# A change to a kernel

A Trainium2 kernel in raw Bass. Each change is traced through the code before it is run; then its result is given, and at the end why.

## The inputs

From the reference program:

~~~python
D_MODEL = 1024
BATCH = 1
SEQ = 256
DEPTH = 2
CHUNK = 64
Q_BLOCK = 128
N_A_LAYERS = DEPTH // 2
N_B_LAYERS = DEPTH - N_A_LAYERS
DIFF_HEADS = 8
DIFF_HEAD_DIM = D_MODEL // (2 * DIFF_HEADS)
DIFF_V_DIM = 2 * DIFF_HEAD_DIM
SB_HEADS = 16
SB_HEAD_DIM = D_MODEL // SB_HEADS
PEER_HEADS = 8
PEER_N_KEYS = 128
PEER_N_EXPERTS = PEER_N_KEYS * PEER_N_KEYS
PEER_TOPK = 16
PEER_QUERY_DIM = 128
PEER_HALF = PEER_QUERY_DIM // 2
PEER_TOKEN_BLOCK = 128
ROPE_THETA = 10000.0
LN_EPS = 1e-5
RMS_EPS = 1e-5
DEEPNORM_ALPHA = (2.0 * DEPTH) ** 0.25
DEEPNORM_BETA = (8.0 * DEPTH) ** -0.25
DEPTH_2 = 4
N_MIXERS = 3
D_FF = 4 * D_MODEL
RMS_EPS_2 = 1e-6
N_BUCKETS = 32
MAX_DISTANCE = 128
N_BIAS_HEADS = 16
A_HEADS = 16
A_HEAD_DIM = 64
IDX_HEADS = 8
IDX_DIM = 64
TOPK_MAX = 256
A_IN = A_HEADS * A_HEAD_DIM + 2 * A_HEAD_DIM + IDX_HEADS * IDX_DIM + IDX_DIM + IDX_HEADS
B_HEADS = 16
B_KV_HEADS = 4
B_HEAD_DIM = 64
WINDOW = 128
B_IN = (B_HEADS + 2 * B_KV_HEADS) * B_HEAD_DIM
def setup_inputs(seed=0):
    out = dict(first_inputs(seed))
    for name, value in second_inputs(seed + 1).items():
        if name != "x":
            out[name + "_2"] = value
    return out
def setup_inputs(seed=0):
    import zlib
    import numpy as np
    out = dict(_drawn_inputs(seed))
    spreads = {}
    factors = {'a_q_gain_2': 8.0,
     'a_k_gain_2': 8.0,
     'b_q_gain_2': 8.0,
     'b_k_gain_2': 8.0,
     'c_q_a_gain_2': 8.0,
     'c_kv_a_gain_2': 8.0,
     'c_q_gain_2': 8.0,
     'c_k_gain_2': 8.0}
    for name, (base, spread) in spreads.items():
        noise = np.random.default_rng([zlib.crc32(name.encode()), seed]).standard_normal(out[name].shape)
        drawn = base * np.exp(spread * noise) if base else spread * noise
        out[name] = __import__('jax').numpy.asarray(drawn.astype(out[name].dtype))
    for name, factor in factors.items():
        out[name] = (out[name] * factor).astype(out[name].dtype)
    return out
~~~

## The kernel

This version passes the check below. Parts that the changes do not touch are left out, as marked.

~~~python
import math
from contextlib import ExitStack
import numpy as np
import concourse.bass as bass
from concourse import mybir
F32 = mybir.dt.float32
F32R = mybir.dt.float32r
U32 = mybir.dt.uint32
I32 = mybir.dt.int32
ALU = mybir.AluOpType
ACT = mybir.ActivationFunctionType
AX = mybir.AxisListType
P = 128
T = 256
NT = T // P
# ... lines 16 to 22 left out
HD = 64
HEADS = 16
# ... lines 25 to 27 left out
KV_HEADS = 4
Q_RANK, KV_RANK, NOPE, ROPE, QK = 256, 128, 64, 32, 96
WINDOW = 128
CLOCK_BRIDGE_START = 2
MASKS = 8
# ... lines 33 to 51 left out
PIECES = 2 * FF // PIECE_FF
# ... lines 53 to 82 left out
        at, width = CONST_COLS[name]
# ... lines 84 to 114 left out
class Counter:
    def __init__(self, sem):
        self.sem, self.total = sem, 0
    def plan(self, n=1):
        before = self.total
        self.total += n
        return before
class Group:
    def __init__(self, bank, filled, freed):
        self.bank, self.filled, self.freed, self.free = bank, filled, freed, freed - 1
class Chunk:
    pass
def build(nc, A, out):
    es = ExitStack()
    with es:
# ... lines 130 to 137 left out
        def sem(name):
            return es.enter_context(nc.semaphore(name))
# ... lines 140 to 144 left out
        qT = heads_arena[:, 0:HEADS * T].rearrange("p (b t) -> p b t", t=T)
        kT = heads_arena[:, HEADS * T:2 * HEADS * T].rearrange("p (b t) -> p b t", t=T)
# ... lines 147 to 165 left out
        neg_logits, probs, probsT = three(0), three(1), three(2)
# ... lines 167 to 182 left out
        kdup = y[:, :, 2 * D:2 * D + 2 * KV_HEADS * HD]
# ... lines 184 to 214 left out
        psum = [es.enter_context(nc.psum_tensor(f"psum{b}", [P, BANK], F32)) for b in range(8)]
# ... lines 216 to 220 left out
        bias_rows = nc.dram_tensor("bias_rows", (HEADS, 384), F32, kind="Internal").ap()
# ... lines 222 to 237 left out
        psum_filled = [sem(f"psum_filled{b}") for b in range(8)]
        psum_freed = [sem(f"psum_freed{b}") for b in range(8)]
# ... lines 240 to 245 left out
        keys_loaded = sem("keys_loaded")
        stored = sem("stored")
        x_ready = Counter(sem("x_ready"))
        in_ready = Counter(sem("in_ready"))
        normed = Counter(sem("normed"))
# ... lines 251 to 256 stand in the diff
        root_asked = Counter(sem("root_asked"))
        root_given = sem("root_given")
        squares_summed = Counter(sem("squares_summed"))
        lambda_asked = sem("lambda_asked")
        lambda_given = sem("lambda_given")
        probs_ready = Counter(sem("probs_ready"))
        unit_done = Counter(sem("unit_done"))
        mask_ready = Counter(sem("mask_ready"))
        sel_ready = Counter(sem("sel_ready"))
        sink_asked = Counter(sem("sink_asked"))
        sink_given = Counter(sem("sink_given"))
        relu_used = Counter(sem("relu_used"))
        stick_log_ready = Counter(sem("stick_log_ready"))
        stick_sp_ready = Counter(sem("stick_sp_ready"))
        stick_w_ready = Counter(sem("stick_w_ready"))
        stick_e_ready = Counter(sem("stick_e_ready"))
        stick_a_ready = Counter(sem("stick_a_ready"))
        angle_ready = sem("angle_ready")
        sine_ready = sem("sine_ready")
        gate_asked = Counter(sem("gate_asked"))
        gate_given = Counter(sem("gate_given"))
        routed = Counter(sem("routed"))
        dotted = Counter(sem("dotted"))
        gelu_given = Counter(sem("gelu_given"))
        added = Counter(sem("added"))
        value_mixed = Counter(sem("value_mixed"))
        weights_ready = Counter(sem("weights_ready"))
        diagonal_ready = Counter(sem("diagonal_ready"))
        raw_landed = [Counter(sem(f"raw_landed{s}")) for s in range(SPLIT_SLOTS)]
        high_ready = Counter(sem("high_ready"))
        low_ready = Counter(sem("low_ready"))
        piece_used = Counter(sem("piece_used"))
        x_high = Counter(sem("x_high"))
        x_low = Counter(sem("x_low"))
        hidden_squared = Counter(sem("hidden_squared"))
        hidden_high = Counter(sem("hidden_high"))
        hidden_low = Counter(sem("hidden_low"))
        fills, frees = [0] * 8, [0] * 8
        slot_uses, slot_release = [0] * SLOTS, [None] * SLOTS
        turn = [0]
        def group(bank, times=1, fill=True):
            g = Group(bank, fills[bank] + 1, frees[bank] + 1)
            fills[bank] += times if fill else 0
            frees[bank] += times
            return g
        def chunk(src, rows, width, slot=None):
            c = Chunk()
            c.slot = turn[0] % SLOTS if slot is None else slot
            turn[0] = c.slot + 1
# ... lines 306 to 314 left out
        class Projection:
            def __init__(self, pieces, slot=None, by_tile=False):
# ... lines 317 to 326 left out
                self.blocks = [block + (group(b % 8),) for b, block in enumerate(todo)]
                for c in self.chunks:
                    c.after = slot_release[c.slot]
                    g = [b for b in self.blocks if b[0] is c][-1][-1]
                    slot_release[c.slot] = (psum_filled[g.bank], g.filled)
# ... lines 332 to 334 left out
        class ProjectionT:
            def __init__(self, pieces):
                self.chunks = [chunk(*piece) for piece in pieces]
                self.groups = []
            def plan_tile(self, t):
                self.groups.append([group(4 * (1 - t) + n) for n in range(len(self.chunks))])
                for c, g in zip(self.chunks, self.groups[t]):
                    slot_release[c.slot] = (psum_filled[g.bank], g.filled)
        class TileProjection:
            def __init__(self, pieces, slots, banks):
                self.chunks = [chunk(*piece, slot) for piece, slot in zip(pieces, slots)]
                self.at = [sum(c.width for c in self.chunks[:n]) for n in range(len(self.chunks))]
                self.banks, self.turn = banks, 0
            def plan(self, t, *which):
                blocks = []
                for n in which:
                    c = self.chunks[n]
                    for c0 in range(0, c.width, BANK):
                        blocks.append((c, c0, self.at[n] + c0, min(BANK, c.width - c0), t, group(self.banks[self.turn % len(self.banks)])))
                        self.turn += 1
                    g = blocks[-1][-1]
                    slot_release[c.slot] = (psum_filled[g.bank], g.filled)
                return blocks
        class Turn:
            def __init__(self, parts, banks=tuple(range(8))):
                self.groups = [(srcs, dst, group(banks[n % len(banks)])) for n, (srcs, dst) in enumerate(parts)]
                self.last = self.groups[-1][2]
# ... lines 362 to 369 left out
            return parts
        class Attention:
            def __init__(self, dv):
                self.dv, self.n = dv, NT * HEADS
                self.per = BANK // dv
# ... lines 375 to 382 stand in the diff
        class Stick:
            def __init__(self):
                n = HEADS
                self.log0, self.sp0, self.w0 = stick_log_ready.plan(n), stick_sp_ready.plan(n), stick_w_ready.plan(n)
                self.e0, self.a0, self.done0 = stick_e_ready.plan(n), stick_a_ready.plan(n), unit_done.plan(n)
                self.s = [group(u % 4) for u in range(n)]
                self.t = [group(4 + u % 2) for u in range(n)]
                self.v = [[group(6 + t, fill=False) for t in range(NT)] for h in range(2)]
        class Index:
            def __init__(self, t):
                self.t, self.used0 = t, relu_used.plan(IDX_HEADS)
                self.s = [group(4 + (u + 2) % 4) for u in range(IDX_HEADS)]
        class Mlp:
            def __init__(self, up, down):
                ups = up.rearrange("(k p) (n c) -> n p k c", p=P, c=PIECE_FF)
                downs = down.rearrange("(n k p) c -> n p k c", p=P, k=PIECE_FF // P)
                half = PIECES // 2
                self.order = [("up", 0), ("up", 1)]
                for n in range(half - 2):
                    self.order += [("up", n + 2), ("down", n)]
                self.order += [("down", half - 2), ("down", half - 1)]
                self.src = [ups[n] if kind == "up" else downs[n] for kind, n in self.order]
# ... lines 405 to 409 left out
                self.squared0, self.hidden_high0, self.hidden_low0 = (c.plan(half) for c in (hidden_squared, hidden_high, hidden_low))
                self.up = [group(4 + n % 2, fill=False) for n in range(half)]
                self.down = [[group(2 * t + c, fill=False) for c in range(2)] for t in range(NT)]
# ... lines 413 to 416 left out
            def piece(self, kind, part):
                k, c = (KB, PIECE_FF) if kind == "up" else (PIECE_FF // P, D)
                return part[:, :].rearrange("p (k c) -> p k c", k=k, c=c)
        class Peer:
            def __init__(self, layer):
                self.layer = layer
                self.x_turn = [Turn(turn_to(x, xT)[0:2])]
                self.key_turn = Turn([([sub_keys[:, b + j, :] for j in range(4)], keysT[:, b:b + 4, :])
# ... lines 425 to 427 left out
                for t in range(NT):
# ... lines 429 to 431 left out
                    self.s.append([group(4 * t + b) for b in range(4)])
# ... lines 433 to 439 left out
                self.mixed = [[group(2 * t + half, fill=False) for half in range(2)] for t in range(NT)]
# ... lines 441 to 449 left out
        bias_row_group = group(5)
# ... lines 451 to 471 left out
        class Layer:
# ... lines 473 to 485 left out
            def plan_selected(self):
# ... lines 487 to 491 left out
                def key_turn(t):
                    return Turn(turn_tile(y[:, :, (HEADS + 2) * HD:(HEADS + 2 + IDX_HEADS) * HD], qT[:, KB:KB + 4, :], t, blocks=4)
                                + turn_tile(kdup, kT, t, blocks=2), (6, 7))
# ... lines 495 to 500 left out
                k0, index0 = key_turn(0), Index(0)
                self.in1[3] = p.plan(1, 3)
                q0 = Turn(turn_tile(y, qT, 0), (4, 5))
                self.in1[0] = p.plan(1, 0)
                self.key_turn, self.index = [k0, key_turn(1)], [index0, Index(1)]
                self.in1[1] = p.plan(1, 1)
                self.sel, self.mask0 = sel_ready.plan(NT), mask_ready.plan(NT * HEADS)
                self.plan_output(A["a_w_out"][self.i], (2, 3), q0, lambda: Turn(turn_tile(y, qT, 1), (4, 5)))
            def plan_window(self):
# ... lines 510 to 512 left out
                def head_turn(t):
                    return Turn(turn_tile(y, qT, t) + turn_tile(kdup, kT, t, blocks=KV_HEADS), (4, 5, 3))
# ... lines 515 to 527 left out
            def plan_latent(self):
# ... lines 529 to 535 left out
                def head_turn(t):
                    return Turn(turn_tile(y, qT, t, blocks=HEADS, width=QK) + turn_tile(k96, kT, t, blocks=HEADS, width=QK),
# ... lines 538 to 543 left out
                self.kv_up = TileProjection([(A["c_w_kv_b"][self.i].rearrange("(k p) n -> p k n", p=P), 1, 2 * D)], (2,), (3, 4, 5))
                lat0 = Turn(turn_tile(o, xT, 0, blocks=3), (6,))
                q0 = self.q_up.plan(0, 0)
                self.lat_turn = [lat0, Turn(turn_tile(o, xT, 1, blocks=3), (7,))]
                kv0 = self.kv_up.plan(0, 0)
# ... lines 549 to 561 stand in the diff
                out1 += self.out.plan(1, 1)
                self.out_blocks = [out0, out1]
                self.mlp_turn = [mlp0, Turn(turn_tile(o, xT, 1), (2, 3))]
            def plan_mlp(self):
                self.mlp = Mlp(A["w_up"][self.n], A["w_down"][self.n])
            def squares_out(self, t):
                return ln_gb[:, t, :] if self.kind == 2 else o[:, t, D:2 * D]
# ... lines 569 to 571 left out
        def heads_of(kind):
            def half(h):
                return slice(HD * (h % 2), HD * (h % 2) + HD)
            if kind == "latent":
                return (lambda h, t: qT[0:QK, h, t * P:(t + 1) * P], lambda h, nk: kT[0:QK, h, 0:nk],
                        lambda h, b: latent_v[:, b, h * HD:(h + 1) * HD])
            q = lambda h, t: qT[half(h), h // 2, t * P:(t + 1) * P]
            if kind == "diff":
                return (q, lambda h, nk: kT[half(h), h // 2, 0:nk],
                        lambda h, b: y[:, b, 2 * D + h // 2 * DIFF_V:2 * D + (h // 2 + 1) * DIFF_V])
            if kind == "selected":
                return q, lambda h, nk: kT[half(h), 0, 0:nk], lambda h, b: y[:, b, D + HD:D + 2 * HD]
            if kind == "window":
                g = HEADS // KV_HEADS
                return (q, lambda h, nk: kT[half(h), h // g, 0:nk],
# ... lines 587 to 592 stand in the diff
        @block.sync
        def _(sp):
            def load_small(name, src):
                at, width = SMALL_COLS[name]
                sp.dma_start(small[:, at:at + width], src.partition_broadcast(P)).then_inc(consts_loaded, 16)
# ... lines 598 to 602 left out
            def load_pieces(m):
                for q, (kind, _) in enumerate(m.order):
# ... lines 605 to 609 left out
                    sp.dma_start(m.piece(kind, raw_piece[n]), m.src[q]).then_inc(raw_landed[n].sem, 16)
# ... lines 611 to 645 left out
            sp.wait_ge(psum_filled[peer0.key_turn.last.bank], peer0.key_turn.last.filled)
# ... lines 647 to 654 left out
            sp.wait_ge(psum_freed[scored.bank], scored.freed)
# ... lines 656 to 658 left out
            for l in layers:
                load_weights(l.inp)
                if l.kind == 2:
# ... lines 662 to 665 left out
            for t in range(NT):
                last = layers[-1].mlp.down[t][1]
                sp.wait_ge(psum_freed[last.bank], last.freed)
# ... lines 669 to 671 left out
        def _(pe):
            def bank_free(g):
                if g.free > 0:
                    pe.wait_ge(psum_freed[g.bank], g.free)
            def copied(g):
                pe.wait_ge(psum_freed[g.bank], g.freed)
            def turns(turn, first=0, last=None):
                for srcs, dst, g in turn.groups[first:last]:
                    bank_free(g)
                    rows = dst.shape[0]
                    for j, src in enumerate(srcs):
                        n = src.shape[0]
                        mm = pe.transpose(psum[g.bank][0:rows, j * P:j * P + n], src, identity[0:n, 0:n])
                    mm.then_inc(psum_filled[g.bank], 1)
            def project(blocks, block0=0, turned=None):
                slot_chunk = None
                for n, (c, c0, _, w, t, g) in enumerate(blocks):
# ... lines 689 to 691 left out
                    bank_free(g)
                    for k in range(c.rows):
                        if n == 0 and turned and k % 4 == 0:
                            copied(turned.groups[k // 4][2])
                        mm = pe.matmul(psum[g.bank][:, 0:w], xT[:, block0 + k, t * P:(t + 1) * P],
                                       c.view[:, k, c0:c0 + w], start=(k == 0), stop=(k == c.rows - 1))
                    mm.then_inc(psum_filled[g.bank], 1)
            def project_turned(p, t):
                for c, g in zip(p.chunks, p.groups[t]):
                    pe.wait_ge(weight_loaded[c.slot], c.loaded)
                    bank_free(g)
# ... lines 703 to 706 left out
                    mm.then_inc(psum_filled[g.bank], 1)
            def turn_normed(turn, n):
                pe.wait_ge(normed.sem, n + 1)
                turns(turn)
            def turn_prepared(turn, n):
                pe.wait_ge(prepared.sem, n + 1)
                turns(turn)
                copied(turn.last)
            def attend(att, kind, first=0, last=NT * HEADS):
                q, k, v = heads_of(kind)
                for i in range(first, last + 4):
# ... lines 718 to 726 stand in the diff
                        u = i - 2
                        h, t, nk = unit(u)
                        g = att.t[u]
                        pe.wait_ge(probs_ready.sem, att.probs0 + u + 1)
                        bank_free(g)
                        for b in range(t + 1):
                            mm = pe.transpose(psum[g.bank][:, b * P:(b + 1) * P], probs[:, u % 3, b * P:(b + 1) * P], identity)
                        mm.then_inc(psum_filled[g.bank], 1)
                    if first <= i - 4 < last:
                        u = i - 4
                        h, t, nk = unit(u)
                        g = att.v[u // att.per]
                        copied(att.t[u])
                        if u % att.per == 0:
                            bank_free(g)
# ... lines 742 to 746 left out
            def stick_attend(s):
                q, k, v = heads_of("stick")
                later, ones = const_at("later"), const_at("ones")
                for i in range(HEADS + 8):
                    if i < HEADS:
                        g = s.s[i]
                        bank_free(g)
                        half = slice(HD * (i % 2), HD * (i % 2) + HD)
                        pe.matmul(psum[g.bank][:, 0:T], kT[half, i // 2, 0:P], qT[half, i // 2, :], start=True, stop=True)
                        pe.matmul(psum[g.bank][:, T:384], kT[half, i // 2, P:T], qT[half, i // 2, P:T], start=True, stop=True)\
                            .then_inc(psum_filled[g.bank], 1)
                    if i == 3:
                        keep_clock(s.v[0][0], 8)
                    if 0 <= i - 4 < HEADS:
# ... lines 761 to 763 left out
                        bank_free(g)
                        sp_ = stick_sp[:, u % 4, :]
                        pe.matmul(psum[g.bank][:, 0:P], later, sp_[:, 0:P], start=True, stop=True)
                        pe.matmul(psum[g.bank][:, P:T], later, sp_[:, P:T], start=True, stop=False)
                        pe.matmul(psum[g.bank][:, P:T], ones, sp_[:, T:384], start=False, stop=True)
                        pe.matmul(psum[g.bank][:, T:384], later, sp_[:, T:384], start=True, stop=True)\
                            .then_inc(psum_filled[g.bank], 1)
                    if 0 <= i - 8 < HEADS:
# ... lines 772 to 774 left out
                        if u % 8 == 0:
                            bank_free(g0)
                            bank_free(g1)
                        a = stick_a[:, u % 2, :]
                        at = slice(u % 8 * HD, u % 8 * HD + HD)
# ... lines 780 to 783 left out
            def peer(p, x_value):
                for t in range(NT):
                    pe.wait_ge(x_ready.sem, x_value + t + 1)
                    turns(p.x_turn[t])
                    if t == 0:
                        pe.wait_ge(keys_loaded, 32 * (p.layer + 1))
                        turns(p.key_turn)
                    copied(p.x_turn[t].last)
                    project_turned(p.q, t)
                    copied(p.key_turn.last)
                    copied(p.q.groups[t][-1])
                    for b in range(4):
# ... lines 796 to 801 left out
                        mm.then_inc(psum_filled[g.bank], 1)
# ... lines 803 to 818 left out
            def keep_clock(g, n):
                bank_free(g)
                for _ in range(n):
                    pe.matmul(psum[g.bank][:, :], identity, const[:, 0:BANK], start=True, stop=True)
            def index_scores(index):
                t = index.t
                for h, g in enumerate(index.s):
                    half = slice(HD * (h % 2), HD * (h % 2) + HD)
                    bank_free(g)
                    pe.matmul(psum[g.bank][:, 0:(t + 1) * P], qT[half, KB + h // 2, t * P:(t + 1) * P],
                              kT[half, 1, 0:(t + 1) * P], start=True, stop=True).then_inc(psum_filled[g.bank], 1)
            PARTS = ((0, 0), (0, 1), (1, 0))
            def mlp(l):
# ... lines 832 to 834 left out
                def up(n, q, i=0):
                    piece_ready(q, i)
                    g = m.up[n]
                    pe.wait_ge(psum_freed[g.bank], i + g.free)
# ... lines 839 to 847 left out
                def down_tile(n, q, t):
                    h, w = split_hidden[n % 2], [m.piece("down", part) for part in split_piece[q % SPLIT_SLOTS]]
                    first, last = n == 0, n == PIECES // 2 - 1
                    for half in range(2):
# ... lines 852 to 854 left out
                        for k in range(PIECE_FF // P):
                            for a, c in PARTS:
                                mm = pe.matmul(psum[g.bank][:, :], h[a][:, k, t * P:(t + 1) * P],
                                               w[c][:, k, half * BANK:(half + 1) * BANK],
# ... lines 859 to 885 left out
            def selected(l):
                project(l.in0[0], turned=l.x_turn[0])
                turn_normed(l.x_turn[1], l.normed0 + 1)
# ... lines 889 to 891 left out
                turn_prepared(l.key_turn[0], l.k_ready[0])
# ... lines 893 to 895 left out
                turns(l.turn[0])
                project(l.in1[0])
                turn_prepared(l.key_turn[1], l.k_ready[1])
                index_scores(l.index[1])
                project(l.in1[1])
                copied(l.turn[0].last)
            def window(l):
                project(l.in0[0], turned=l.x_turn[0])
                turn_normed(l.x_turn[1], l.normed0 + 1)
# ... lines 905 to 909 left out
                turns(l.turn[0])
                project(l.in1[1])
                copied(l.turn[0].last)
            def latent(l):
                project(l.in0, turned=l.x_turn[0])
                turn_normed(l.x_turn[1], l.normed0 + 1)
# ... lines 916 to 919 left out
                turns(l.lat_turn[1])
                project(l.kv_blocks[0], block0=2)
                copied(l.lat_turn[1].last)
                project(l.q_blocks[1])
                project(l.kv_blocks[1], block0=2)
# ... lines 925 to 930 stand in the diff
                project(l.out_blocks[0][0:1], turned=l.out_turn[0])
                pe.wait_ge(prepared.sem, l.q_ready[1] + 1)
                turns(l.turn[1])
                project(l.out_blocks[0][1:2])
                copied(l.turn[1].last)
                attend(l.att, kind, HEADS, NT * HEADS)
# ... lines 937 to 939 left out
                turn_normed(l.mlp_turn[0], l.normed0 + 2)
                project(l.out_blocks[1][1:2])
                turn_normed(l.mlp_turn[1], l.normed0 + 3)
# ... lines 943 to 948 left out
            bank_free(bias_row_group)
            pe.matmul(psum[bias_row_group.bank][0:HEADS, 0:384], rel_bias[0:N_BUCKETS, :],
                      const_at("bucket_of")[0:N_BUCKETS, :], start=True, stop=True)\
                .then_inc(psum_filled[bias_row_group.bank], 1)
# ... lines 953 to 976 left out
            for n, g in enumerate(bias_groups):
                bank_free(g)
                pe.matmul(psum[g.bank][:, :], const_at("flip"), bias_mirrored[:, 2 * n:2 * n + 2, :], start=True, stop=True)\
                    .then_inc(psum_filled[g.bank], 1)
            for l in layers:
                turn_normed(l.x_turn[0], l.normed0)
                if l.kind == 0:
                    selected(l)
                elif l.kind == 1:
                    window(l)
# ... lines 987 to 991 left out
        def _(act):
            def filled(g):
                act.wait_ge(psum_filled[g.bank], g.filled)
            def turns(turn, scales=None, first=0, last=None):
                for n, (srcs, dst, g) in enumerate(turn.groups[first:last]):
                    filled(g)
                    w = srcs[0].shape[0]
                    src = psum[g.bank][0:dst.shape[0], 0:w * len(srcs)].rearrange("p (b t) -> p b t", t=w)
                    act.activation(dst, src, ACT.Copy, scale=scales[n] if scales else 1.0).then_inc(psum_freed[g.bank], 1)
            def outputs(blocks, to):
                for _, _, at, w, t, g in blocks:
                    filled(g)
                    act.activation(to(t, at, w), psum[g.bank][:, 0:w], ACT.Copy).then_inc(psum_freed[g.bank], 1)
# ... lines 1005 to 1007 left out
            def exps(att, sink0=None, first=0, last=NT * HEADS):
                for u in range(first, last):
                    h, t, nk = unit(u)
                    act.wait_ge(psum_freed[att.s[u].bank], att.s[u].freed)
                    if u >= 3:
                        act.wait_ge(psum_filled[att.t[u - 3].bank], att.t[u - 3].filled)
# ... lines 1014 to 1040 left out
            def stick_weight(s, u):
                act.wait_ge(psum_freed[s.t[u].bank], s.t[u].freed)
                w = stick_w[:, u % 8, :]
                act.activation(w, w, ACT.Exp).then_inc(stick_e_ready.sem, 1)
            def peer(p, before, after):
                for t in range(NT):
# ... lines 1047 to 1050 left out
                    for n, g in enumerate(p.q.groups[t]):
                        filled(g)
                        act.activation(qT[:, 4 * n:4 * n + 4, t * P:(t + 1) * P], psum[g.bank][:, :].rearrange("p (b t) -> p b t", b=4),
                                       ACT.Copy).then_inc(psum_freed[g.bank], 1)
                    for b in range(4):
                        g = p.s[t][b]
                        filled(g)
                        act.activation(scores[:, t, b * BANK:(b + 1) * BANK], psum[g.bank][:, :], ACT.Copy)\
                            .then_inc(psum_freed[g.bank], 1)
# ... lines 1060 to 1096 left out
            def relus(index):
                nk = (index.t + 1) * P
                for h, g in enumerate(index.s):
# ... lines 1100 to 1102 left out
                    act.activation(relus8[:, h, 0:nk], psum[g.bank][:, 0:nk], ACT.Relu, scale=HD ** -0.5)\
                        .then_inc(psum_freed[g.bank], 1)
            def high_part(m, q, i=0):
# ... lines 1106 to 1109 left out
                elif m.split_after[q]:
                    act.wait_ge(*m.split_after[q])
                act.activation(split_piece[n][0][:, :], raw_piece[n], ACT.Copy).then_inc(high_ready.sem, 1)
            def split_input(l, t):
                for j, (_, dst, g) in enumerate(l.mlp_turn[t].groups):
                    act.wait_ge(psum_freed[g.bank], g.freed)
                    act.activation(split_x[0][:, 4 * j:4 * j + 4, t * P:(t + 1) * P], dst, ACT.Copy).then_inc(x_high.sem, 1)
            def mlp(l):
                m = l.mlp
                def hidden_high_part(n, i=0):
# ... lines 1120 to 1123 left out
                    act.activation(h, psum[g.bank][:, :], ACT.Relu).then_inc(psum_freed[g.bank], 1)
                    act.wait_ge(psum_freed[g.bank], i + g.freed)
# ... lines 1126 to 1151 left out
            filled(bias_row_group)
            act.activation(scratch[0:HEADS, 0:384], psum[bias_row_group.bank][0:HEADS, 0:384], ACT.Copy)\
                .then_inc(psum_freed[bias_row_group.bank], 1)
# ... lines 1155 to 1168 left out
            root(ln_roots[2], 1)
            peer(peer1, ln_roots[2], ln_roots[3])
            def mirrored_back(first, last):
                for n in range(first, last):
                    g = bias_groups[n]
# ... lines 1174 to 1179 stand in the diff
                for n in range(2):
                    outputs(l.in0[n], to_y)
                root(l.root["q0"], HEADS)
                for n in range(2, 4):
# ... lines 1184 to 1196 stand in the diff
                root(l.root["q1"], HEADS)
                turns(l.out_turn[0])
                turns(l.turn[1])
            def window(l):
                for n in range(2):
                    outputs(l.in0[n], to_y)
                root(l.root["q0"], HEADS)
                outputs(l.in0[2], to_y)
# ... lines 1205 to 1217 stand in the diff
                outputs(l.in1, lambda t, at, w: o[:, t, at:at + w])
                root(l.root["l1"], 2)
                def queries(t):
                    outputs(l.q_blocks[t], to_y)
                    for b in l.q_blocks[t]:
                        act.wait_ge(psum_freed[b[-1].bank], b[-1].freed)
                    act.activation(qT[:, :, t * P:t * P + QK], y[:, t, 0:HEADS * QK].rearrange("p (h d) -> p h d", d=QK),
                                   ACT.Square).then_inc(heads_squared.sem, 1)
                def keys(t):
                    for _, _, at, w, _, g in l.kv_blocks[t]:
                        filled(g)
                        h, n = at // (2 * HD), w // (2 * HD)
                        src = psum[g.bank][:, 0:w].rearrange("p (h d) -> p h d", d=2 * HD)
                        act.activation(latent_v[:, t, h * HD:(h + n) * HD].rearrange("p (h d) -> p h d", d=HD),
                                       src[:, :, NOPE:2 * HD], ACT.Copy)
                        act.activation(k96[:, t, h * QK:(h + n) * QK].rearrange("p (h d) -> p h d", d=QK)[:, :, 0:NOPE],
                                       src[:, :, 0:NOPE], ACT.Copy).then_inc(psum_freed[g.bank], 1)
                    for b in l.kv_blocks[t]:
                        act.wait_ge(psum_freed[b[-1].bank], b[-1].freed)
                    act.wait_ge(prepared.sem, l.lat_ready[t] + 1)
                    act.activation(kT[:, :, t * P:t * P + QK], k96[:, t, :].rearrange("p (h d) -> p h d", d=QK),
# ... lines 1239 to 1245 left out
                turns(l.turn[0], None, 0, 3)
                root(l.root["q1"], HEADS)
                turns(l.turn[0], None, 3)
# ... lines 1249 to 1251 left out
                turns(l.turn[1])
            def attended(l):
                sink0 = l.sink0 if l.kind == 1 else None
                exps(l.att, sink0, HEADS, HEADS + 8)
                added_to = l.out_blocks[0][-1][-1]
                act.wait_ge(psum_freed[added_to.bank], added_to.freed)
# ... lines 1258 to 1265 left out
                act.wait_ge(psum_freed[added_to.bank], added_to.freed)
# ... lines 1267 to 1274 left out
            for l in layers:
                for t in range(NT):
                    if before:
                        g = before.mlp.down[t][1]
                        act.wait_ge(psum_freed[g.bank], g.freed)
                    squares(t, o[:, t, D:2 * D])
                    root(l.root[f"n{t}"], 1)
                if l.kind == 0:
                    selected(l)
                elif l.kind == 1:
                    window(l)
# ... lines 1286 to 1291 left out
        def _(dve):
# ... lines 1293 to 1303 left out
            def filled(g):
                dve.wait_ge(psum_filled[g.bank], g.filled)
            def copied(g):
                dve.wait_ge(psum_freed[g.bank], g.freed)
# ... lines 1308 to 1327 left out
            def rotate(v, n, width, c, s, r, done=None):
                half = width // 2
                dve.tensor_tensor(r[:, :, 0:half], v[:, :, half:width], over(s[:, 0:half], n), ALU.mult)
                then(dve.tensor_tensor(r[:, :, half:width], v[:, :, 0:half], over(s[:, half:width], n), ALU.mult))
# ... lines 1332 to 1337 left out
            def attend(att, kind, mask0=None, sink0=None, first=0, last=NT * HEADS, between=None):
                scale = QK ** -0.5 if kind == "latent" else HD ** -0.5
                for i in range(first, last + 5):
                    if between and i == first + 4:
                        between()
                    if i < last:
                        h, t, nk = unit(i)
                        filled(att.s[i])
                        if mask0 is None:
                            mask = (chunk_mask if kind == "diff" else causal_mask)[:, t, 0:nk]
                        else:
                            dve.wait_ge(mask_ready.sem, mask0 + i + 1)
                            mask = masks[:, i % MASKS, 0:nk]
# ... lines 1351 to 1357 stand in the diff
                            copied(att.s[i])
                            dve.tensor_tensor(sink_term[:, i - 7:i + 1], neg_max[:, i - 7:i + 1], neg_sink[:, h - 7:h + 1],
                                              ALU.subtract).then_inc(sink_asked.sem, 1)
                    if first <= i - 2 < last:
                        u = i - 2
                        _, _, nk = unit(u)
                        filled(att.t[u])
                        if u >= 3:
                            dve.wait_ge(unit_done.sem, att.done0 + u - 2)
                        dve.tensor_copy(probsT[:, u % 3, 0:nk], psum[att.t[u].bank][:, 0:nk]).then_inc(psum_freed[att.t[u].bank], 1)
                    u = i - 5
                    if u >= first and (u + 1) % att.per == 0:
                        g = att.v[u // att.per]
                        h, t, _ = unit(u)
                        some = slice(u + 1 - att.per, u + 1)
# ... lines 1373 to 1378 left out
                        dve.tensor_tensor(o[:, t, at:at + BANK].rearrange("p (n d) -> p n d", d=att.dv),
                                          psum[g.bank][:, :].rearrange("p (n d) -> p n d", d=att.dv),
                                          each(rstd[:, 0:att.per], att.dv), ALU.mult).then_inc(psum_freed[g.bank], 1)
                        copied(g)
            def add_to_x(blocks, scale):
                for _, _, at, w, t, g in blocks:
                    filled(g)
                    dve.scalar_tensor_tensor(x[:, t, at:at + w], x[:, t, at:at + w], scale, psum[g.bank][:, 0:w],
                                             ALU.mult, ALU.add).then_inc(psum_freed[g.bank], 1)
# ... lines 1388 to 1399 left out
            def route(p, t, h):
                tops, places = (a.rearrange("p (h c k) -> p h c k", c=2, k=TOPK) for a in (top_v, top_i))
                s = [scores[:, t, (c * PEER_HEADS + h) * PEER_KEYS:(c * PEER_HEADS + h + 1) * PEER_KEYS] for c in range(2)]
                def best_eight(chains, n):
                    found = [mark(dve.max(v[:, n:n + 8], row)) for row, v, _ in chains]
# ... lines 1405 to 1408 left out
                def taken(chains):
                    for row, v, _ in chains:
# ... lines 1411 to 1423 left out
                best = slice(h * TOPK, (h + 1) * TOPK)
                pairs = [(candidates, best_v[:, best], best_i[:, best])]
# ... lines 1426 to 1468 left out
            def add_mixed(p, t):
                dve.wait_ge(value_mixed.sem, p.mixed0 + pe_picks((t + 1) * SEL))
                dve.wait_ge(added.sem, p.added0 + (t + 1) * SEL - pe_picks((t + 1) * SEL))
                for half, g in enumerate(p.mixed[t]):
                    part = slice(half * BANK, (half + 1) * BANK)
                    dve.tensor_tensor(x[:, t, part], peer_sum[:, t, part], psum[g.bank][:, :], ALU.add)\
                        .then_inc(psum_freed[g.bank], 1)
# ... lines 1476 to 1508 left out
            def stick_attend(s):
                def logs(u):
# ... lines 1511 to 1520 left out
                    dve.tensor_tensor(w, z, w, ALU.subtract).then_inc(psum_freed[s.s[u].bank], 1)
                def less_later(u):
# ... lines 1523 to 1525 left out
                    dve.tensor_tensor(w, w, psum[s.t[u].bank][:, 0:384], ALU.subtract).then_inc(psum_freed[s.t[u].bank], 1)
                def values(n):
                    dve.wait_ge(unit_done.sem, s.done0 + 8 * (n + 1))
                    for t, g in enumerate(s.v[n]):
                        dve.tensor_copy(o[:, t, n * BANK:(n + 1) * BANK], psum[g.bank][:, :]).then_inc(psum_freed[g.bank], 1)
# ... lines 1531 to 1539 left out
            def normed_input(l, n, root):
# ... lines 1541 to 1545 left out
                dve.tensor_scalar(o[:, t, 0:D], x[:, t, :], rstd[:, 0:1], None, ALU.mult).then_inc(normed.sem, 1)
            def turns_with_gain(turn, column):
                for n, (srcs, dst, g) in enumerate(turn.groups):
                    filled(g)
                    dve.tensor_tensor(dst, psum[g.bank][:, 0:P * len(srcs)].rearrange("p (b t) -> p b t", t=P),
                                      each(gainT[:, column + 4 * n:column + 4 * n + len(srcs)], P), ALU.mult)\
                        .then_inc(psum_freed[g.bank], 1)
            def index_sum(index):
                t, nk = index.t, (index.t + 1) * P
                for h, g in enumerate(index.s):
# ... lines 1556 to 1558 left out
                    if h == 0:
                        dve.tensor_scalar(s, relus8[:, h, 0:nk], w, None, ALU.mult).then_inc(relu_used.sem, 1)
                    else:
                        dve.scalar_tensor_tensor(s, relus8[:, h, 0:nk], w, s, ALU.mult, ALU.add).then_inc(relu_used.sem, 1)
                    dve.wait_ge(relu_used.sem, index.used0 + h + 1)
            def select(t):
                row, mask = sel_mask[:, t, 0:(t + 1) * P], causal_mask[:, t, 0:(t + 1) * P]
# ... lines 1566 to 1570 left out
                dve.tensor_tensor(row, row, mask, ALU.add).then_inc(sel_ready.sem, 1)
# ... lines 1572 to 1599 left out
            def angles():
                half = ROPE // 2
# ... lines 1602 to 1636 left out
            def latent_heads(l, t, part, done=None):
                rows, to = (y[:, t, 0:HEADS * QK], qT) if part == "q" else (k96[:, t, :], kT)
# ... lines 1639 to 1648 left out
            def split_input(l, t):
                for j, (_, dst, g) in enumerate(l.mlp_turn[t].groups):
                    dve.wait_ge(x_high.sem, l.mlp.x_high0 + 2 * t + j + 1)
                    here = (slice(None), slice(4 * j, 4 * j + 4), slice(t * P, (t + 1) * P))
                    dve.tensor_tensor(split_x[1][here], dst, split_x[0][here], ALU.subtract).then_inc(x_low.sem, 1)
            def mlp(l):
                m = l.mlp
                def square(n, i=0):
                    g, sq = m.up[n], squared[:, n % 2, :]
                    dve.wait_ge(psum_freed[g.bank], i + g.freed)
# ... lines 1659 to 1677 left out
            def mlp_to_x(l, t):
# ... lines 1679 to 1683 left out
                for half, g in enumerate(m.down[t]):
                    part = x[:, t, half * BANK:(half + 1) * BANK]
                    dve.tensor_tensor(part, part, psum[g.bank][:, :], ALU.add).then_inc(psum_freed[g.bank], 1)
# ... lines 1687 to 1738 left out
            def selected(l):
# ... lines 1740 to 1748 left out
            def window(l):
# ... lines 1750 to 1763 left out
            def attended(l):
                mask0, sink0 = None if l.kind == 2 else l.mask0, l.sink0 if l.kind == 1 else None
                attend(l.att, KINDS[l.kind], mask0, sink0, HEADS, NT * HEADS, lambda: add_to_x(l.out_blocks[0], 1.0))
# ... lines 1767 to 1777 left out
            for l in layers:
# ... lines 1779 to 1781 left out
                if l.kind == 0:
                    selected(l)
                elif l.kind == 1:
                    window(l)
# ... lines 1786 to 1793 left out
        def _(pool):
            def gathers(p, t):
                rows = A["peer_uv"].rearrange("l e d -> (l e) d")
                for h in range(PEER_HEADS):
                    pool.wait_ge(routed.sem, p.routed0 + t * PEER_HEADS + h + 1)
                    for k in range(h * TOPK, (h + 1) * TOPK):
# ... lines 1800 to 1803 left out
                        elif at % GATHER_SLOTS == 8:
                            pool.wait_ge(psum_filled[p.q.groups[1][1].bank], p.q.groups[1][1].filled)
# ... lines 1806 to 1809 left out
            def unit_masks(l, t, before):
                for u in range(t * HEADS, (t + 1) * HEADS):
                    h, _, nk = unit(u)
                    user = l.att.s[u - MASKS] if u >= MASKS else before.att.s[u - MASKS] if before else None
                    if user:
                        pool.wait_ge(psum_freed[user.bank], user.freed)
                    other = sel_mask[:, t, 0:nk] if l.kind == 0 else const_at("window_mask")[:, T - nk:T]
                    pool.tensor_tensor(masks[:, u % MASKS, 0:nk], bias8[:, h, T - nk:T], other, ALU.add).then_inc(mask_ready.sem, 1)
            pool.wait_ge(psum_freed[bias_row_group.bank], bias_row_group.freed)
# ... lines 1819 to 1826 left out
            for t in range(NT):
                gathers(peer1, t)
            for g in bias_groups[4:]:
                pool.wait_ge(psum_freed[g.bank], g.freed)
            before = None
# ... lines 1832 to 1837 stand in the diff
                    unit_masks(l, t, before)
                before = l
_RENAMED = {"positions_2": "positions", "rel_bias_2": "rel_bias", "norm_mix_2": "norm_mix", "norm_mlp_2": "norm_mlp",
            "w_up_2": "w_up", "w_down_2": "w_down", "a_w_in_2": "a_w_in", "a_q_gain_2": "a_q_gain",
            "a_k_gain_2": "a_k_gain", "a_w_out_2": "a_w_out", "b_w_in_2": "b_w_in", "b_q_gain_2": "b_q_gain",
# ... lines 1843 to 1845 left out
def kernel(**inputs):
# ... lines 1847 to 1854 left out
    for name, value in list(laid_out.items()) + [("const", constants())]:
        a = _np.ascontiguousarray(value)
        arrays[f"in_{name}"] = a
        args[_RENAMED.get(name, name)] = nc.dram_tensor(f"in_{name}", a.shape, _mybir.dt.from_np(a.dtype),
                                                        kind="ExternalInput").ap()
    out = nc.dram_tensor("out_y", (1, T, D), F32, kind="ExternalOutput").ap()
# ... lines 1861 to 1863 left out
~~~

## The check

Each version is built for the chip and then run in the instruction-level simulator with its race detector on. The run must end, and the outputs must be finite and agree with the reference within bounds. A version can fail by a data race, a semaphore race, a deadlock, NaN or inf, wrong values, a read of memory that it has not written, or a refusal by the build. The simulator fills memory that was never written with NaN and refuses most reads of bytes that still belong to an earlier tile. The race detector takes semaphore waits and drains, with what follows from them, as order. Queue order serves between TensorE's matmuls and transposes, except in the row-tile case below; on another engine it does not order a compute instruction's write after an earlier compute instruction's read, whatever the distance. It also counts as data races, when nothing orders them, two engines on one PSUM bank and 32-partition quadrant, reads included; two matmuls from different row tiles of one tiling mode into one bank and quadrant; and two Pool instructions in which different Q7 cores both read or both write the same 16 partitions, the cores being counted from each operand's start partition. A wait on an engine's compute instruction covers its earlier compute instructions. Most reads of SBUF or PSUM bytes last written under another tensor's name are refused, padding included.

## Change 1, to the kernel above

~~~diff
--- before.py
+++ after.py
@@ -251,6 +251,7 @@
         prepared = Counter(sem("prepared"))
         heads_squared = Counter(sem("heads_squared"))
         down_done = Counter(sem("down_done"))
+        zeroed = Counter(sem("zeroed"))
         mirrored_loaded = sem("mirrored_loaded")
         dve_step = sem("dve_step")
         act_step = sem("act_step")
@@ -375,8 +376,15 @@
                 self.probs0 = probs_ready.plan(self.n)
                 self.done0 = unit_done.plan(self.n)
                 self.s, self.t, self.v = [], [], []
-            def plan(self, first, last):
-                self.s += [group(u % 3) for u in range(first, last)]
+            def plan(self, first, last, paired=False):
+                if paired:
+                    for n in range(first // 2, last // 2):
+                        g = group(n % 3)
+                        later = Group(g.bank, g.filled, g.freed + 1)
+                        frees[g.bank] += 1
+                        self.s += [g, later]
+                else:
+                    self.s += [group(u % 3) for u in range(first, last)]
                 self.t += [group(3 + u % 3) for u in range(first, last)]
                 self.v += [group(6 + g % 2, fill=False) for g in range(first // self.per, last // self.per)]
                 return self
@@ -549,13 +557,15 @@
                 self.q_blocks, self.kv_blocks = [q0, self.q_up.plan(1, 0)], [kv0, self.kv_up.plan(1, 0)]
                 self.plan_output(A["c_w_out"][self.i], (3, 2), head_turn(0), lambda: head_turn(1))
             def plan_output(self, w_out, slots, turn0, turn1):
-                self.att.plan(0, HEADS)
+                paired = self.kind < 2
+                self.zeroed0 = zeroed.plan(2) if paired else None
+                self.att.plan(0, HEADS, paired)
                 self.out = TileProjection(column_chunks(w_out, D), slots, (6, 7))
                 out_turn0 = Turn(turn_tile(o, xT, 0), (4, 5))
                 out0 = self.out.plan(0, 0)
                 self.turn = [turn0, turn1()]
                 out0 += self.out.plan(0, 1)
-                self.att.plan(HEADS, NT * HEADS)
+                self.att.plan(HEADS, NT * HEADS, paired)
                 self.out_turn = [out_turn0, Turn(turn_tile(o, xT, 1), (4, 5))]
                 out1 = self.out.plan(1, 0)
                 mlp0 = Turn(turn_tile(o, xT, 0), (0, 1))
@@ -587,6 +597,11 @@
                         lambda h, b: y[:, b, D + (KV_HEADS + h // g) * HD:D + (KV_HEADS + h // g + 1) * HD])
             return (q, lambda h, nk: kT[half(h), h // 2, 0:nk], lambda h, b: y[:, b, D + h * HD:D + (h + 1) * HD])
         KINDS = ("selected", "window", "latent")
+        def paired_keys(kind, h, nk):
+            at = 2 if kind == "selected" else h // (HEADS // KV_HEADS) * 2
+            return kT[:, at:at + 2, 0:nk]
+        def pair_cols(u, nk):
+            return slice(u % 2 * nk, u % 2 * nk + nk)
         def unit(u):
             return u % HEADS, u // HEADS, (u // HEADS + 1) * P
         block = es.enter_context(nc.Block())
@@ -718,9 +733,14 @@
                     if i < last:
                         h, t, nk = unit(i)
                         g = att.s[i]
-                        bank_free(g)
-                        pe.matmul(psum[g.bank][:, 0:nk], q(h, t), k(h, nk), start=True, stop=True)\
-                            .then_inc(psum_filled[g.bank], 1)
+                        if kind not in ("selected", "window"):
+                            bank_free(g)
+                            pe.matmul(psum[g.bank][:, 0:nk], q(h, t), k(h, nk), start=True, stop=True)\
+                                .then_inc(psum_filled[g.bank], 1)
+                        elif i % 2 == 0:
+                            bank_free(g)
+                            pe.matmul(psum[g.bank][:, 0:2 * nk], qT[:, h // 2, t * P:(t + 1) * P], paired_keys(kind, h, nk),
+                                      start=True, stop=True).then_inc(psum_filled[g.bank], 1)
                     if kind == "diff" and i == 2:
                         keep_clock(att.v[1], CLOCK_BRIDGE_START)
                     if first <= i - 2 < last:
@@ -925,6 +945,10 @@
                 turn_prepared(l.turn[0], l.q_ready[0])
             def attend_tiles(l):
                 kind = KINDS[l.kind]
+                if l.kind < 2:
+                    pe.wait_ge(zeroed.sem, l.zeroed0 + 2)
+                if l.kind == 0:
+                    keep_clock(l.att.v[0], CLOCK_BRIDGE_START)
                 attend(l.att, kind, 0, HEADS)
                 copied(l.att.v[HEADS // l.att.per - 1])
                 turns(l.out_turn[0])
@@ -1174,6 +1198,18 @@
                     filled(g)
                     act.activation(bias8[:, 2 * n:2 * n + 2, :], psum[g.bank][:, :].rearrange("p (h k) -> p h k", h=2),
                                    ACT.Copy, scale=HD ** 0.5).then_inc(psum_freed[g.bank], 1)
+            def keys_apart(turn, t, at, pairs):
+                srcs, _, g = turn.groups[-1]
+                filled(g)
+                here = slice(t * P, (t + 1) * P)
+                heads = psum[g.bank][:, 0:P * pairs].rearrange("p (b t) -> p b t", t=P)
+                to = kT[:, at:at + 2 * pairs, here].rearrange("p (b r) t -> p b r t", r=2)
+                if len(srcs) > pairs:
+                    act.activation(kT[:, 1, here], psum[g.bank][:, P:2 * P], ACT.Copy)
+                for r in range(2):
+                    half = slice(HD * r, HD * r + HD)
+                    last = act.activation(to[half, :, r, :], heads[half, :, :], ACT.Copy)
+                last.then_inc(psum_freed[g.bank], 1)
             def to_y(t, at, w):
                 return y[:, t, at:at + w]
             def selected(l):
@@ -1184,13 +1220,15 @@
                     outputs(l.in0[n], to_y)
                 root(l.root["k0"], 1)
                 outputs(l.in1[2], to_y)
-                turns(l.key_turn[0])
+                turns(l.key_turn[0], None, 0, -1)
+                keys_apart(l.key_turn[0], 0, 2, 1)
                 relus(l.index[0])
                 outputs(l.in1[3], to_y)
                 turns(l.turn[0])
                 outputs(l.in1[0], to_y)
                 root(l.root["k1"], 1)
-                turns(l.key_turn[1])
+                turns(l.key_turn[1], None, 0, -1)
+                keys_apart(l.key_turn[1], 1, 2, 1)
                 relus(l.index[1])
                 outputs(l.in1[1], to_y)
                 exps(l.att, None, 0, HEADS)
@@ -1205,13 +1243,15 @@
                 root(l.root["k0"], KV_HEADS)
                 outputs(l.in1[2], to_y)
                 outputs(l.in1[0], to_y)
-                turns(l.turn[0])
+                turns(l.turn[0], None, 0, -1)
+                keys_apart(l.turn[0], 0, 0, KV_HEADS)
                 root(l.root["k1"], KV_HEADS)
                 outputs(l.in1[1], to_y)
                 exps(l.att, l.sink0, 0, HEADS)
                 root(l.root["q1"], HEADS)
                 turns(l.out_turn[0])
-                turns(l.turn[1])
+                turns(l.turn[1], None, 0, -1)
+                keys_apart(l.turn[1], 1, 0, KV_HEADS)
             def latent(l):
                 outputs(l.in0, lambda t, at, w: o[:, t, at:at + w])
                 root(l.root["l0"], 2)
@@ -1351,7 +1391,8 @@
                         if i >= 3:
                             dve.wait_ge(probs_ready.sem, att.probs0 + i - 2)
                         least = 3e38 if sink0 is None else neg_sink[:, h:h + 1]
-                        dve.tensor_tensor_reduce(out=neg_logits[:, i % 3, 0:nk], in0=psum[att.s[i].bank][:, 0:nk], in1=mask,
+                        cols = pair_cols(i, nk) if kind in ("selected", "window") else slice(0, nk)
+                        dve.tensor_tensor_reduce(out=neg_logits[:, i % 3, 0:nk], in0=psum[att.s[i].bank][:, cols], in1=mask,
                                                  scale=-scale, scalar=least, op0=ALU.add, op1=ALU.min,
                                                  accum_out=neg_max[:, i:i + 1]).then_inc(psum_freed[att.s[i].bank], 1)
                         if sink0 is not None and i % 8 == 7:
@@ -1832,6 +1873,12 @@
             for l in layers:
                 if l.kind == 2:
                     continue
+                pool.wait_ge(normed.sem, l.normed0 + 1)
+                apart = kT[:, 2:4, :] if l.kind == 0 else kT[:, 0:2 * KV_HEADS, :]
+                apart = apart.rearrange("p (b r) t -> p b r t", r=2)
+                for r in range(2):
+                    pool.memset(apart[HD * (1 - r):HD * (2 - r), :, r, :], 0.0).then_inc(zeroed.sem, 1)
+                    pool.wait_ge(zeroed.sem, l.zeroed0 + r + 1)
                 for t in range(NT):
                     if l.kind == 0:
                         pool.wait_ge(sel_ready.sem, l.sel + t + 1)
~~~

### Trace

1. The hunks, in order.
- A counter `zeroed`, which takes one semaphore.
- `Attention.plan(paired)`: one bank of 0-2 per two heads, with `later = Group(g.bank, g.filled, g.freed + 1)`.
- `plan_output`: `zeroed.plan(2)` for kinds 0 and 1, and both attention plans paired.
- `paired_keys`: two kT blocks. `pair_cols`: half of the columns used.
- PE `attend`: one matmul per even i, 2*nk columns wide.
- `attend_tiles`: a wait on `zeroed`, and for kind 0 two clock matmuls in bank 6.
- ACT `keys_apart`: writes the two partition halves of each key block into separate kT blocks. The key turns leave out their last group.
- DVE: the reduce reads `cols`.
- Pool: a wait on `normed`, then two memsets of kT halves, each waited.

2. Counts of the paired plan. Pair n takes bank n%3, so units 0,1 use bank 0, units 2,3 bank 1, units 4,5 bank 2 and units 6,7 bank 0. With F fills and R frees before it on a bank, `group` gives filled F+1, freed R+1, free R. `later` gives filled F+1, freed R+2. `frees` ends at R+2 and `fills` at F+1. The DVE reduce increments `psum_freed[att.s[i].bank]` once for each of the two units, and PE increments filled once per pair. The next pair on the bank gets free R+2, so PE waits for both reads. A middle trip, i=16, is n=8 on bank 2. The first half ended with n=7 on bank 1. The last pair is n=15, units 30,31, on bank 0. The counts agree.

3. Do other waits on `att.s` still name the right event? `exps` waits for `att.s[u].freed`, which is R+1 for an even unit and R+2 for an odd one. Both increments come from DVE in program order. The sink step at i=7 waits for the later value of pair 3, which covers the earlier reduces. Pool's `att.s[u - MASKS]` remains one group per unit: `self.s += [g, later]` keeps 32 entries, and negative indices still reach units 24 to 31 of `before`. These waits hold.

4. Can the earlier issue deadlock? At i=6, PE needs units 0 and 1 freed on bank 0. PE had already passed the waits `probs_ready` for units up to 3, so those reads are done. At i=30 it needs units 24 and 25, while probabilities up to unit 27 have been waited. At odd i the scores already exist, so DVE is never starved. No cycle appears.

5. Matmul legality. qT[:, h//2, ...] has head h on partitions 0-63 and h+1 on 64-127. The moving operand is kT[:, at:at+2, 0:nk], at most 2*256 = 512 columns, and the output is 512 fp32, exactly one bank. The bias product already uses a three-dimensional moving operand against a flat output. The first block must hold keys in the low half and zeros above; the second holds the reverse. The product's columns 0:nk then give head h, and nk:2nk give h+1. `pair_cols` takes u%2*nk, which matches.

6. Key block indices. Window: h//4*2 gives 0,0,0,0,2,2,2,2,..,6, and h, h+1 always share a group. `keys_apart(..., 0, KV_HEADS)` writes blocks 0:8, with block 2b+r taking half r of transposed block b. Selected: at=2, and `keys_apart(..., 2, 1)` writes blocks 2,3. There srcs has 2 entries, 2 > 1, so block 1 gets PSUM columns 128:256, which `index_scores` reads as kT[half, 1]. Block 0 has no printed selected-kind reader left except `heads_of`'s k, which is no longer used there.

7. Is the last group really the keys? `turn_tile(kdup, kT, t, blocks=2)` and the window's four-block form come last, and 2 or 4 blocks fit one 512-column bank. `turns(..., None, 0, -1)` drops only that group. Its freed increment is attached to the last activation. The two or three activations run on one engine, and a wait on the last covers the earlier ones. PE waits through `copied(l.turn[0].last)`, and through `turn_prepared` for the key turns. PSUM input and SBUF output both start on partition 0 or 64, legal for ACT. The bank belongs to ACT until that increment.

8. Do the memset and the key writes collide? For r=0 the memset covers partitions 64:128 of even blocks, while ACT writes 0:64. For r=1 it is the reverse. The bytes are disjoint, and all T columns are zeroed. PE waits for `l.zeroed0 + 2` before the first product, so no unwritten or stale half is read. In layers of kinds 0, 1, 2, 0 the bases are 0, 2 and, for the last, 4, and Pool skips kind 2, so the increments match.

9. Does the memset overtake earlier readers of kT? Pool waits for `normed0 + 1`, the new layer's first norm. That DVE instruction follows the previous layer's MLP addition for tile 0, whose down product was filled by PE after all attention. The wait therefore covers kT's attention reads and the latent scratch use of kT. For layer 0, ACT's layer work follows `peer(peer1, ...)`. If an MLP buffer shared `heads_arena`, tile 1's last down product could still be reading it. Lines 147 to 165 are left out, so no such view is shown. The same holds for a hidden square scratch inside kT during head preparation; neither can be asserted.

10. Q7 cores. Core 0 of the first memset starts at partition 64, while a full-width tensor_tensor has core 4 there. Pool waits for `zeroed` after each memset, so the following masks are ordered. The previous layer's masks were consumed by DVE before `normed`, so they come earlier too. The Trainium skill's GPSIMD page demands a completion wait between cores that cross partitions, and these waits supply it. A Pool memset into SBUF is legal, and its three free dimensions reduce to block and column.

11. Does Pool's new wait close a cycle? `normed` for a layer depends on DVE and ACT after the previous MLP, and not on this layer's masks. The previous layer's masks were all issued before Pool reaches this point. PE's `zeroed` wait comes after the norm's own turn. No cycle.

12. Clock matmuls. `keep_clock(l.att.v[0], 2)` waits bank 6 free. Key turns and index scores in bank 6, half-array products included, have been freed by then. No fill is counted, and the attention value product writes the bank later from the same queue with full-array use, so no row-tile conflict arises. identity and const are long loaded. The group is fill=False and its free value does not change.

13. Second tile. `keys_apart(l.turn[1], 1, 0, KV_HEADS)` writes columns 128:256 only. The first tile's products read 0:128, so early writing is harmless. `copied(l.turn[1].last)` precedes the second half of attention. DVE's second read at nk:2nk stays inside the bank, and its PSUM operand remains a single one.

14. Weighing. Counts, layout, zeros, waits and shapes all close. The riskiest new access is the Pool memset of kT. Against attention readers it is closed by `pool.wait_ge(normed.sem, l.normed0 + 1)`, and toward PE by `pe.wait_ge(zeroed.sem, l.zeroed0 + 2)`. What remains is unseen aliasing of the arena. The forecast is a pass.

Verdict before the run: it passes the check (chance of passing: 77 in 100).

### Result

The version passed the check. It also gave the right result on a Trainium2 chip.

## Why change 1 passed

A near version failed with a data race:

~~~text
RaceCondition: Serialization hazard (Pool instruction with Q7 core 0 writing SBUF partitions 64-79 then Pool instruction with Q7 core 4 writing SBUF partitions 64-79): the earlier instruction is Pool instruction #535 and engine Pool is only synchronized with Pool instructions through #278 when the current instruction issues; two Q7 cores both reading, or both writing, the same 16 SBUF partitions at the same time can corrupt data and hang the Pool engine (seen on trn2 hardware). Make the Pool engine wait for the earlier instruction's completion before it issues the current one.
Earlier instruction:
[cut]
~~~

From that version to this one:

~~~diff
--- before.py
+++ after.py
@@ -559,5 +559,5 @@
             def plan_output(self, w_out, slots, turn0, turn1):
                 paired = self.kind < 2
-                self.zeroed0 = zeroed.plan() if paired else None
+                self.zeroed0 = zeroed.plan(2) if paired else None
                 self.att.plan(0, HEADS, paired)
                 self.out = TileProjection(column_chunks(w_out, D), slots, (6, 7))
@@ -947,5 +947,5 @@
                 kind = KINDS[l.kind]
                 if l.kind < 2:
-                    pe.wait_ge(zeroed.sem, l.zeroed0 + 1)
+                    pe.wait_ge(zeroed.sem, l.zeroed0 + 2)
                 if l.kind == 0:
                     keep_clock(l.att.v[0], CLOCK_BRIDGE_START)
@@ -1877,6 +1877,7 @@
                 apart = kT[:, 2:4, :] if l.kind == 0 else kT[:, 0:2 * KV_HEADS, :]
                 apart = apart.rearrange("p (b r) t -> p b r t", r=2)
-                pool.memset(apart[HD:P, :, 0, :], 0.0)
-                pool.memset(apart[0:HD, :, 1, :], 0.0).then_inc(zeroed.sem, 1)
+                for r in range(2):
+                    pool.memset(apart[HD * (1 - r):HD * (2 - r), :, r, :], 0.0).then_inc(zeroed.sem, 1)
+                    pool.wait_ge(zeroed.sem, l.zeroed0 + r + 1)
                 for t in range(NT):
                     if l.kind == 0:
~~~

The place most likely to break is Pool against Pool. `apart[HD * (1 - r):HD * (2 - r), :, r, :]` with r=0 starts at partition 64, so its Q7 core 0 writes partitions 64-79. The masks' `pool.tensor_tensor(masks[:, u % MASKS, 0:nk], ...)` starts at partition 0, so there core 4 writes 64-79. The rule comes from the message: two cores may not both write the same 16 partitions with no completion wait between the instructions, even though the buffers differ.

The near version incremented `zeroed` only on the memset of partitions 0-63 and had no Pool wait on it. Its message names core 0 writing 64-79, then core 4 writing 64-79, with Pool synchronized only through #278 when #535 was the earlier instruction. The pair is likely the upper-half memset and the first mask after it; the message does not name the buffers.

Now each memset increments `zeroed`, and `pool.wait_ge(zeroed.sem, l.zeroed0 + r + 1)` follows it. The r=0 wait ends the hazardous write before any mask. Two increments per layer need `zeroed.plan(2)` and PE's `l.zeroed0 + 2`, so both zero halves exist before the first paired product. In the other direction, a previous layer's masks are consumed before `normed` lets Pool reach the memset.

The trace in hindsight. The forecast was right. Step 10 decided it: it found core 0 against core 4 at partition 64 and closed the pair with the `zeroed` waits. One citation there is false: "demands a completion wait between cores that cross partitions". The GPSIMD page asks for that wait where an instruction reads partitions that a different core wrote in the preceding one; the write-write rule here stands in the message. Step 14 ranked the Pool memset of kT as riskiest and weighed it against attention readers and PE, while the near run broke on Pool alone. The bank counts of steps 2 and 4 recount correctly. Step 9 left a doubt about aliasing in `heads_arena`, whose views are left out; the pass shows no race there in the simulator, and the chip run gave the right result.

To carry over. When a Pool instruction on a partition subset is added beside full-width Pool instructions, count the Q7 cores from each operand's start partition, and look for a Pool wait on the completion of the earlier one, even when the buffers differ.
